# A change to a kernel

A Trainium2 kernel in raw Bass. Each change is traced through the code before it is run; then its result is given, and at the end why.

## The inputs

From the reference program:

~~~python
D_MODEL = 1024
BATCH = 1
SEQ = 256
DEPTH = 2
N_A = DEPTH // 2
N_B = DEPTH - N_A
HEAD_DIM = 64
CHUNK = 128
N_SG = 12
SG_WIDTH = N_SG * HEAD_DIM
DIL_PAIRS = ((128, 1), (512, 4), (2048, 16))
HEADS_PER_DIL = 4
N_DIL_HEADS = HEADS_PER_DIL * len(DIL_PAIRS)
DIL_Q_WIDTH = N_DIL_HEADS * HEAD_DIM
DIL_OUT_WIDTH = HEADS_PER_DIL * HEAD_DIM
N_MEM = 256
MEM_HEADS = 4
MEM_WIDTH = MEM_HEADS * HEAD_DIM
N_EXPERTS = 16
N_EXPERT_GROUPS = 4
EXPERTS_PER_GROUP = N_EXPERTS // N_EXPERT_GROUPS
TOP_K = 2
D_EXPERT = 1024
MOE_BLOCK = 128
ALPHA = (2 * DEPTH) ** 0.25
BETA = (8 * DEPTH) ** -0.25
LN_EPS = 1e-5
ATT_SCALE = 1.0 / math.sqrt(HEAD_DIM)
DEPTH_2 = 1
GRID_W = 64
MEM_LEN = 256
N_BRANCHES = 3
RET_HEADS = 4
RET_QK_DIM = 128
RET_V_DIM = 256
RET_CHUNK = 128
ROPE_BASE = 10000.0
NA_HEADS = 8
NA_HEAD_DIM = 64
NA_ROWS = 8
NA_COLS = 16
XA_HEADS = 4
XA_HEAD_DIM = 128
MOE_GROUPS = 4
MOE_EXPERTS_PER_GROUP = 4
MOE_TOP_K = 2
MOE_D_FF = 512
RMS_EPS = 1e-6
GN_EPS = 1e-5
def setup_inputs(seed=0):
    out = dict(first_inputs(seed))
    for name, value in second_inputs(seed + 1).items():
        if name != "x":
            out[name + "_2"] = value
    return out
def setup_inputs(seed=0):
    import zlib
    import numpy as np
    out = dict(_drawn_inputs(seed))
    spreads = {}
    factors = {'sg_ln_g': 8.0,
     'sg_ln_b': 2.734,
     'ret_norm_gain_2': 37.502,
     'na_rpb_2': 21.359,
     'g_mem_2': 8.0,
     'b_router_expert_2': 64.0,
     'g_final_2': 8.733,
     'g_ffn_2': 6.824,
     'b_router_group_2': 7.82}
    for name, (base, spread) in spreads.items():
        noise = np.random.default_rng([zlib.crc32(name.encode()), seed]).standard_normal(out[name].shape)
        drawn = base * np.exp(spread * noise) if base else spread * noise
        out[name] = jnp.asarray(drawn.astype(out[name].dtype))
    for name, factor in factors.items():
        out[name] = (out[name] * factor).astype(out[name].dtype)
    return out
~~~

## The kernel

This version passes the check below. Parts that the changes do not touch are left out, as marked.

~~~python
import math
import numpy as np
import concourse.bass as bass
from concourse import mybir
from concourse.alu_op_type import AluOpType as ALU
F32 = mybir.dt.float32
F32R = mybir.dt.float32r
I32 = mybir.dt.int32
ACT = mybir.ActivationFunctionType
AX = mybir.AxisListType
P = 128
T, D = 256, 1024
TC, DC = T // P, D // P
# ... lines 14 to 22 left out
N_EXP, N_GRP, PER_GRP = 16, 4, 4
# ... lines 24 to 27 left out
RING = 6
CHUNK = 4096
PIECE = CHUNK
RAW = RING
CAP = P // 2
LAST = (5, 5, 2)
MORE = T // CAP - 1
BANKS = 4
ROWS = 4
C_IDENT, C_FLIP, C_BEFORE, C_ONES, C_IOTA = 0, 128, 256, 384, 512
C_EARLIER, C_NAMASK, C_MHALF, C_ALPHA = 640, 656, 720, 728
C_ZERO = 856
C_N = 984
def constants():
    c = np.zeros((P, C_N), np.float32)
    c[:, C_IDENT:C_IDENT + P] = np.eye(P)
# ... lines 44 to 50 left out
    c[:, C_IOTA:C_IOTA + P] = np.arange(P)[None] % CAP
# ... lines 52 to 64 left out
    half = RET_QK // 2
# ... lines 66 to 75 left out
L0 = dict(memN=8960, memT=0, sgw=4096, swT=5632, u=7424, gv=8960, qmT=10496, oT=2048, p=11008, pT=12032, bs=14336)
L1 = dict(dist=8192, oT=1536, qT=2560, kT=4096, v=5632, qmT=7168)
L1_MEM = dict(p=(13568, 14080), pT=(15104, 7680))
L1_DIL = dict(p=(0, 9728), pT=(11264, 10496, 13568, 12800))
# ... lines 80 to 82 left out
XA = dict(H=0, mv=2048, qT=3072, gate=4096, p=6144, oT=7168, pT=0)
NA = dict(qT=3072, kT=6144, v=2048, gate=4096, p=11264, oT=7168, pT=0)
RET = dict(q=0, k=1024, qT=2048, kT=3072, v=4096, rg=6144, D=8192, sd=10240, tmp=11264, y=0, yT=4096, gate=2048)
W_AB, W_ROPE = 14336, 15360
W_CENTERED = 11520
W_RANK = 2816
# ... lines 89 to 95 stand in the diff
NORM_AT = {name: 2 * (n + 1) for n, name in enumerate(NORM_ORDER)}
def build(nc, a, out):
    from contextlib import ExitStack
    with ExitStack() as ctx:
        def sb(name, shape, dt=F32):
            return ctx.enter_context(nc.sbuf_tensor(name, shape, dt))
        ring = sb("ring", [P, RING, CHUNK])
        x_at = nc.sbuf_base
        x = sb("x", [P, TC, D])
        xT = sb("xT", [P, DC, T])
# ... lines 106 to 118 stand in the diff
        mem2 = [prm[:, 0, 1, :], mkv[:, 0].rearrange("p k n -> p (k n)")]
        wr = sb("wr", [P, DC, 16])
        wr2 = sb("wr2", [P, DC, 20])
        br = sb("br", [P, TC, 16])
        br2 = sb("br2", [P, TC, 20])
        dec = sb("dec", [P, 8])
        stats = sb("stats", [P, 8, 6])
        mv8 = sb("mv8", [P, 8, 2])
        var8 = sb("var8", [P, 8])
        rstd = sb("rstd", [P, 8])
        att_mx = sb("att_mx", [P, 64])
        att_nm = sb("att_nm", [P, 64])
        att_sum = sb("att_sum", [P, 64])
        att_rec = sb("att_rec", [P, 64])
        rt = sb("rt", [P, 13, 32])
        rsm = sb("rsm", [P, 16, 8])
        sel = sb("sel", [P, TC, N_EXP])
        gates = sb("gates", [P, TC, N_EXP])
        slot_main = sb("slot_main", [P, TC, N_EXP])
# ... lines 138 to 143 stand in the diff
        RB = {"v": psum[0:4], "a": psum[4:8]}
        sems = {}
        def S(name):
            if name not in sems:
                sems[name] = ctx.enter_context(nc.semaphore(name))
            return sems[name]
        def W(at, *shape):
            n = int(np.prod(shape))
            ap = work[:, at:at + n]
            if len(shape) == 1:
                return ap
            names = "abc"[:len(shape)]
            return ap.rearrange(f"p ({' '.join(names)}) -> p {' '.join(names)}", **dict(zip(names, shape)))
        ident = con[:, C_IDENT:C_IDENT + P]
        flip = con[:, C_FLIP:C_FLIP + P]
        before = con[:, C_BEFORE:C_BEFORE + P]
        ones = con[:, C_ONES:C_ONES + P]
        iota = con[:, C_IOTA:C_IOTA + P]
# ... lines 162 to 167 left out
        def cols(w, c0, n):
# ... lines 169 to 229 left out
        def plus(a, b):
            return a + b if not isinstance(a, int) else b + a
        class Pass:
            def __init__(self, wg, wu, wd, width, n0, slots, before, more, joining=()):
                self.wg, self.wu, self.wd, self.width, self.n0 = wg, wu, wd, width, n0
                self.group = 4 if width == 512 else 2
                self.slots, self.more = slots, more
                self.nq = D * width // (P * PIECE)
                self.cols = width // 2
                self.pieces = 3 * self.nq * N_EXP
                E = N_EXP
                order = []
                for k in range(RING + 1):
                    order += [RING + m for m, at in enumerate(joining) if at == k]
                    order += [(n0 + k) % RING] if k < RING else []
                latest = {place: k - len(order) for k, place in enumerate(order)}
                self.place, self.last, self.landed, uses = [], [], [], {m: sum(o.uses.get(m, 0) for o in before) for m in order}
                for i in range(self.pieces):
                    place = min((m for m in order if m < RING or i < AHEAD), key=latest.get)
                    self.last.append(latest[place])
                    latest[place] = i
                    uses[place] += 1
                    self.place.append(place)
                    self.landed.append(16 * uses[place])
                self.uses = {m: self.place.count(m) for m in order}
# ... lines 255 to 262 stand in the diff
                return S(("more_" if self.more else "moe_") + name)
            def base(self, p):
                return {k: self.before[k] if p is None else p * self.per[k] + self.before[k] for k in self.per}
            def skip(self, eng, names):
                for name in names.split():
                    eng.sem_inc(self.sem(name), MORE * self.per[name])
            def at(self, matrix, e, q):
                nq = self.nq
                if matrix == "gate":
                    return q if e == 0 else nq + 3 * nq * (e - 1) + nq + q
                if matrix == "up":
                    return nq + 3 * nq * e + q
# ... lines 275 to 280 stand in the diff
                per = DC // self.group
                to = xq[g % 2] if self.group == 4 else xe[:, g % 2]
                return to[:, part * per:(part + 1) * per, :]
            def token(self, e, c):
                at = e % self.group * CAP
                return (xq[e // 4 % 2] if self.group == 4 else xe[:, e // 2 % 2])[:, c, at:at + CAP]
            def room(self, i):
                return ring[:, self.place[i], :] if self.place[i] < RING else W(W_MORE_RING + (self.place[i] - RING) * CHUNK, CHUNK)
            def there(self, i, B):
                return self.sem("piece%d" % self.place[i]), plus(16 * (i // RAW + 1), B["piece"]) if self.more else self.landed[i]
            def again(self, eng, one):
                with eng.Fori(0, MORE) as p:
                    one(self, p, 0, N_EXP)
        phases, extras = [], []
# ... lines 295 to 318 left out
        def _(pe):
# ... lines 320 to 402 left out
            def scores(A, n, q, keys, bias=None):
                t, heads = A.pairs[n]
                width = A.width(n)
                for first in range(0, A.sources, A.together(n)):
# ... lines 407 to 411 left out
                    for g in range(first, min(A.sources, first + A.together(n))):
# ... lines 413 to 416 left out
                        last = [pe.matmul(o[a_], lhsT=q(heads[a_], t, g), rhs=keys(heads[a_], g)[:, 0:width], start=(bias is None), stop=True)
# ... lines 418 to 466 left out
            def drain(r, first=BANKS):
                for by in emptied[r][-BANKS:][:first]:
                    pe.wait_ge(*by)
            def by_tiles(ws, act, k, product, order=None, ready=None):
                done = {}
                for t in range(TC):
                    for half, w in enumerate(ws):
# ... lines 474 to 477 left out
            def keep(k, last):
                for t in range(TC):
                    for half in range(2):
                        by_rows = x[:, t, half * 512:(half + 1) * 512].rearrange("p (j n) -> p n j", j=ROWS)
                        ins = pe.matmul(psum[2 * t + half].rearrange("p (n j) -> p n j", j=ROWS), lhsT=alpha_ident, rhs=by_rows, start=False, stop=last)
                        if last:
                            ins.then_inc(phases[k].sem("scattered"), 1)
            def keep_first():
                acc = W(W_ACC, TC, 2, 512)
                for n in range(2 * TC):
                    pe.wait_ge(S("z_v"), 9 + n)
                    drain("v", n + 1)
                    pe.matmul(psum[n], lhsT=ident, rhs=acc[:, n // 2, n % 2, :], start=True, stop=False)
            def close(k):
                for n in range(2 * TC):
                    pe.matmul(psum[n], lhsT=zeros, rhs=con[:, 0:512], start=False, stop=True).then_inc(phases[k].sem("scattered"), 1)
# ... lines 494 to 502 stand in the diff
                    pe.wait_ge(sem("pick"), plus(TC * (g + 1), B["pick"]))
                    n, width = DC // ph.group, ph.group * CAP
                    terms = [(src, t) for t in range(TC) for src in ((x_hi, x_lo) if ph.group == 4 else (x,))]
                    for c in range(n):
                        at = (n * part + c) * P
                        for k, (src, t) in enumerate(terms):
                            ins = pe.matmul(to[:, c * width:(c + 1) * width], lhsT=src[:, t, at:at + P], rhs=pick[:, t, :],
                                            start=(k == 0), stop=(k == len(terms) - 1))
                    ins.then_inc(sem("gathered"), 1)
                def piece(matrix, e, q):
# ... lines 513 to 521 stand in the diff
                    for c in chunks:
                        q, b = divmod(c, per)
                        if b == 0:
                            piece(matrix, e, q)
                        w = ph.room(ph.at(matrix, e, q))[:, b * ph.width:(b + 1) * ph.width]
                        ins = in_halves(to, F, ph.token(e, c), w, c == 0, c == DC - 1)
                        if b == per - 1:
                            ins.then_inc(sem("used"), 1)
                def down(e):
                    for c in range(2 * F // P):
                        q, b = divmod(c, 4)
                        if b == 0:
                            w = piece("down", e, q).rearrange("p (b n) -> p b n", b=4)
# ... lines 535 to 541 stand in the diff
                    pe.wait_ge(sem("y"), plus(e + 1, B["y"]))
                    pe.wait_ge(sem("pickT"), plus(e + 1, B["pickT"]))
                    for t in range(TC):
                        for half in range(2):
                            rows_h = slice(half * CAP, (half + 1) * CAP)
                            ins = pe.matmul(psum[2 * t + half], lhsT=pickT[rows_h, t, :], rhs=y[rows_h, :],
# ... lines 548 to 553 stand in the diff
                        ins = pe.transpose(y_bank[:, c * P:(c + 1) * P], h[:, c * P:(c + 1) * P], ident)
                    ins.then_inc(sem("t_full"), 1)
                def turn_pick(e):
# ... lines 557 to 562 stand in the diff
                    if g < n_group:
                        pe.wait_ge(sem("xe"), plus(ph.group * g + part, B["xe"]))
                        gather(g, part, to)
                if first == 0 and ph.group == 4:
                    pe.wait_ge(S("x_lo"), TC)
                    gather(0, 0, m_bank)
                    gather(0, 1, y_bank)
                    gather(0, 2, u_bank)
                    pe.wait_ge(sem("xe"), plus(2, B["xe"]))
# ... lines 572 to 574 left out
                    pe.wait_ge(sem("xe"), plus(4, B["xe"]))
                    up("gate", g_bank, 0, range(4, DC))
                    gather_next(-1, y_bank)
                elif first == 0:
                    gather(0, 0, m_bank)
                    gather(0, 1, y_bank)
                    pe.wait_ge(sem("xe"), plus(1, B["xe"]))
# ... lines 582 to 589 stand in the diff
                        pe.wait_ge(sem("silu"), plus(e + 1, B["silu"]))
# ... lines 591 to 610 stand in the diff
                drain("a")
                for m, i in enumerate(ph.on_ring[-RING:]):
                    freed[ph.n0 + ph.chunks - RING + m] = (ph.sem("used"), ph.before["used"] + i + 1)
                early = N_EXP - LAST[k]
                experts(ph, None, 0, early)
                fills = pe.value_load(fullest[0:1, 0:1])
                if k < DEPTH:
                    with pe.If(fills > CAP):
                        experts(ph, None, early, N_EXP)
                        extras[k].again(pe, experts)
                        keep(k, True)
                    with pe.Else():
                        extras[k].skip(pe, "used gathered t_full pick_turned")
                        experts(ph, None, early, N_EXP, closing=True)
                else:
                    with pe.If(fills <= CAP):
                        extras[k].skip(pe, "used gathered t_full pick_turned")
                        experts(ph, None, early, N_EXP, closing=True)
                    with pe.Else():
                        experts(ph, None, early, N_EXP)
# ... lines 631 to 917 left out
        def _(act):
            took = [0]
            counted = {}
# ... lines 921 to 924 left out
            def step(ins):
                counted["act_step"] = counted.get("act_step", 0) + 1
                ins.then_inc(S("act_step"), 1)
                act.wait_ge(S("act_step"), counted["act_step"])
# ... lines 929 to 947 left out
            def weights(A, n):
                for a_ in range(2):
                    I = A.task(n, a_)
# ... lines 951 to 953 left out
                    act.activation(p, src, ACT.Exp, bias=att_mx[:, I:I + 1], scale=-1.0,
                                   accum_out=att_sum[:, I:I + 1]).then_inc(S("att_p"), 1)
            def turn_weights(A, n):
# ... lines 957 to 960 left out
                for first in range(0, blocks, 4):
                    m = min(4, blocks - first)
                    empty(pT[:, first:first + m, :].rearrange("p b k -> p (b k)"), "att_pT", n=m * P)
            def routed(k):
                act.wait_ge(S("logit_max"), k)
                e, lgt, nm, sm = rt[:, 1, :], rt[:, 0, :], rsm[:, 0, :], rsm[:, 1, :]
                if k < 3:
                    for c in range(TC):
                        act.activation(e[:, c * 16:(c + 1) * 16], lgt[:, c * 16:(c + 1) * 16], ACT.Exp, bias=nm[:, c:c + 1],
                                       accum_out=sm[:, c:c + 1]).then_inc(S("logit_exp"), 1)
                else:
                    act.activation(rt[:, 3, :], rt[:, 2, :], ACT.Exp).then_inc(S("logit_exp"), 1)
                    act.activation(rsm[:, 3, :], rsm[:, 2, :], ACT.Exp).then_inc(S("logit_exp"), 1)
# ... lines 974 to 980 stand in the diff
                    act.copy(ph.tokens(g, part), of.rearrange("p (c s) -> p c s", c=DC // ph.group)).then_inc(sem("xe"), 1)
                def gate(e):
                    act.wait_ge(sem("used"), plus(ph.at("gate", e, ph.nq - 1) + 1, B["used"]))
                    if e > 0:
                        act.wait_ge(sem("h"), plus(e, B["h"]))
                    act.activation(silu[:, 0:F], g_bank[:, 0:F], ACT.Silu).then_inc(sem("silu"), 1)
                if first == 0 and ph.group == 4:
                    tokens(0, 0, m_bank)
                    tokens(0, 1, y_bank)
                    tokens(0, 2, u_bank)
                    tokens(0, 3, m_bank)
                    gate(0)
                    tokens(1, 0, y_bank)
                elif first == 0:
                    tokens(0, 0, m_bank)
                    tokens(0, 1, y_bank)
                    tokens(1, 0, m_bank)
                    gate(0)
# ... lines 999 to 1012 stand in the diff
                act.wait_ge(S("slots"), k + 1)
                fills = act.value_load(fullest[0:1, 0:1])
                with act.If(fills > CAP):
# ... lines 1016 to 1022 stand in the diff
            turn(W(L0["memT"], DC, T), DC, "memT")
            empty(mkv[:, 0, 1, :], "mkv")
            turn(xT, DC, "xT")
            gv, u = W(L0["gv"], TC, SGW), W(L0["u"], 6, T)
            empty(W(L0["qmT"], 2, T), "qm", scale=-HD ** -0.5)
# ... lines 1028 to 1139 left out
            act.activation(lg[:, 1, :], lg[:, 0, :], ACT.Exp, scale=-1.0).then_inc(S("dec_exp"), 1)
# ... lines 1141 to 1164 left out
            empty(xT[:, 4:8, P:2 * P], "xT")
            took[0] += 2
            for c in range(TC):
                act.wait_ge(S("norm"), NORM_AT["ffn"] - TC + 1 + c)
                act.copy(x_hi[:, c, :], x[:, c, :]).then_inc(S("x_hi"), 1)
            routed(3)
            expert_layer(2)
            for c in range(TC):
                for half in range(2):
                    act.wait_ge(phases[2].sem("scattered"), 4 * 2 + 2 * c + half + 1)
                    act.activation(W(W_MORE_RING, TC, 2, 512)[:, c, half, :], psum[2 * c + half], ACT.Square,
                                   accum_out=att_sum[:, 2 * c + half:2 * c + half + 1]).then_inc(S("squared"), 1)
        @block.vector
        def _(dve):
            took = [0]
            counted = {"dve_step": 0, "centered": 0, "squared": 0, "rstd": 0, "att": 0, "sc": 0}
            def bank():
                took[0] += 1
                dve.wait_ge(S("v_full"), took[0])
# ... lines 1184 to 1188 left out
            def step(ins):
                counted["dve_step"] += 1
                ins.then_inc(S("dve_step"), 1)
                dve.wait_ge(S("dve_step"), counted["dve_step"])
            def steps(todo):
                for ins in todo:
                    counted["dve_step"] += 1
                    ins.then_inc(S("dve_step"), 1)
                dve.wait_ge(S("dve_step"), counted["dve_step"])
# ... lines 1198 to 1210 left out
            def variance(at, var, eps, scale=None):
                if scale is None:
                    dve.tensor_scalar(var8[:, at], var, eps, None, ALU.add).then_inc(S("var"), 1)
                else:
                    dve.tensor_scalar(var8[:, at], var, scale, eps, ALU.mult, ALU.add).then_inc(S("var"), 1)
            def wait_rstd():
                counted["rstd"] += 1
                dve.wait_ge(S("rstd"), counted["rstd"])
# ... lines 1219 to 1232 left out
            def layer_norm(src, dst, width, slot, params, measured=False, from_psum=False, tiles=range(TC), via=None):
                w = width // 2
                g, b = prm[:, slot, 0, 0:width], prm[:, slot, 1, 0:width]
                for c in tiles:
# ... lines 1237 to 1243 left out
                    if from_psum:
                        for half in range(2):
                            cs = slice(half * w, (half + 1) * w)
                            dve.scalar_tensor_tensor(out=dst[:, c, cs], in0=src(c, half), scalar=mv8[:, c, 0:1], in1=g[:, cs],
                                                     op0=ALU.subtract, op1=ALU.mult).then_inc(S("centered"), 1)
                        counted["centered"] += 2
                        dve.wait_ge(S("centered"), counted["centered"])
# ... lines 1251 to 1255 left out
                    if via is None:
                        dve.scalar_tensor_tensor(out=dst[:, c, :], in0=dst[:, c, :], scalar=rstd[:, c:c + 1], in1=b,
                                                 op0=ALU.mult, op1=ALU.add).then_inc(S("norm"), 1)
                    else:
                        to_rows(dst[:, c, :], via[:, c, :], rstd[:, c:c + 1], b, ALU.add)
            def halves(of, width):
                return lambda c, half: of[:, c, half * width // 2:(half + 1) * width // 2]
            def rms_norm(src, dst, g, ready=None, by_row=False):
                for c in range(TC):
                    counted["squared"] += 1
                    dve.wait_ge(S("squared"), counted["squared"])
# ... lines 1267 to 1275 left out
            def peaks(A, n, slopes=None, dist=None):
# ... lines 1277 to 1279 left out
                else:
# ... lines 1281 to 1284 left out
                    for first in range(0, A.sources, A.together(n)):
                        for a_ in range(2):
                            b = bank()
                            for g in range(first, min(A.sources, first + A.together(n))):
                                dve.scalar_tensor_tensor(out=src[a_][:, g * width:(g + 1) * width], in0=dist[:, g, t, 0:width],
                                                         scalar=slopes(g, heads[a_]), in1=b[:, (g - first) * width:(g - first + 1) * width],
                                                         op0=ALU.mult, op1=ALU.add).then_inc(S("att_sc"), 1)
                for a_ in range(2):
                    I = A.task(n, a_)
                    if A.sources > 1:
                        dve.wait_ge(S("att_sc"), A.scored[n, (A.sources - 1) // A.together(n) * A.together(n), a_])
                    dve.tensor_reduce(att_mx[:, I:I + 1], src[a_], AX.X, ALU.min).then_inc(S("att_nm"), 1)
            def normal(A, n):
                for a_ in range(2):
                    I = A.task(n, a_)
# ... lines 1300 to 1330 left out
            def slots(k):
# ... lines 1332 to 1336 left out
                def count():
                    dve.tensor_scalar(slot_more[:], r, -1.0, None, ALU.add)
                    step(dve.tensor_reduce(fullest_f[:], b[:, 32:48], AX.X, ALU.max))
                    dve.tensor_copy(fullest[:], fullest_f[:]).then_inc(S("slots"), 1)
# ... lines 1341 to 1372 left out
            def route_2(k):
# ... lines 1374 to 1376 left out
                dve.tensor_tensor(full, b[:, 0:40].rearrange("p (c e) -> p c e", c=TC), br2[:], ALU.add).then_inc(S("logits_read"), 1)
# ... lines 1378 to 1382 left out
                for c in range(TC):
                    todo.append(dve.tensor_scalar(rsm[:, 2, 4 * c:4 * c + 4], lgrp[:, c, :], rsm[:, 0, c:c + 1], None, ALU.subtract))
                    todo.append(dve.tensor_tensor(groups(rt[:, 2, 16 * c:16 * c + 16]), lexp[:, c],
                                                  rsm[:, 1, 4 * c:4 * c + 4].unsqueeze(2).to_broadcast([P, 4, 4]), ALU.subtract))
# ... lines 1387 to 1397 left out
                steps([dve.tensor_reduce(rsm[:, 7, 0:2], rt[:, 7, :].rearrange("p (c e) -> p c e", c=TC), AX.X, ALU.add),
                       dve.tensor_reduce(rsm[:, 8, 0:2], rsm[:, 3, :].rearrange("p (c g) -> p c g", c=TC), AX.X, ALU.add)])
                steps([dve.reciprocal(rsm[:, 9, 0:2], rsm[:, 7, 0:2]), dve.reciprocal(rsm[:, 10, 0:2], rsm[:, 8, 0:2])])
                steps(dve.tensor_scalar(gates[:, c, :], rt[:, 7, c * 16:(c + 1) * 16], rsm[:, 9, c:c + 1], rsm[:, 10, c:c + 1],
                                        ALU.mult, ALU.mult) for c in range(TC))
                return slots(k)
# ... lines 1404 to 1412 stand in the diff
                    shape = [P, ph.group, CAP]
                    for c in range(TC):
                        its = ph.slots[:, c, ph.group * g:ph.group * (g + 1)].unsqueeze(2).to_broadcast(shape)
                        dve.tensor_tensor(pick[:, c, :].rearrange("p (n s) -> p n s", s=CAP), iota[:, 0:CAP].unsqueeze(1).to_broadcast(shape), its,
                                          ALU.is_equal).then_inc(sem("pick"), 1)
                def mark_gated(e):
                    if e > 0:
                        dve.wait_ge(sem("pick_turned"), plus(e, B["pick_turned"]))
# ... lines 1421 to 1432 stand in the diff
                for e in range(first, end):
                    dve.wait_ge(sem("silu"), plus(e + 1, B["silu"]))
# ... lines 1435 to 1446 stand in the diff
                dve.wait_ge(S("slots"), k + 1)
                fills = dve.value_load(fullest[0:1, 0:1])
                with dve.If(fills > CAP):
# ... lines 1450 to 1456 stand in the diff
                    dve.wait_ge(phases[k].sem("scattered"), 4 * k + 2 * c + half + 1)
                    return psum[2 * c + half]
                return part
# ... lines 1460 to 1474 left out
            layer_norm(halves(gv, SGW), gv, SGW, 0, 32)
# ... lines 1476 to 1547 left out
            def join(gate_at):
# ... lines 1549 to 1551 left out
                for half in range(2):
                    for t in range(TC):
# ... lines 1554 to 1557 left out
                        else:
                            step(dve.tensor_tensor(gate[:, t, cs], b[:], gate[:, t, cs], ALU.mult))
                            dve.tensor_tensor(comb[:, t, cs], comb[:, t, cs], gate[:, t, cs], ALU.add).then_inc(S("joined_v"), 1)
# ... lines 1561 to 1595 left out
            def rotate(name, t):
# ... lines 1597 to 1604 left out
                dve.tensor_tensor(dd[:, :, 1, :], ts[2], ts[3], ALU.add).then_inc(S("rope_v"), 1)
                counted["rope"] = counted.get("rope", 0) + 1
                dve.wait_ge(S("rope_v"), counted["rope"])
# ... lines 1608 to 1630 left out
            for h in range(RET_HEADS):
                dve.scalar_tensor_tensor(out=Dm[:, h, :], in0=AB[:, 1, :], scalar=ls[:, 4 + h:5 + h], in1=Dm[:, h, :],
                                         op0=ALU.mult, op1=ALU.add).then_inc(S("ret_e"), 1)
# ... lines 1634 to 1649 left out
            steps([dve.bn_stats(stats[:, n, :], y[:, t, vs]) for n, (t, vs) in enumerate(cells)])
            steps([dve.bn_aggr(mv8[:, n, :], stats[:, n:n + 1, :]) for n in range(len(cells))])
            variance(slice(0, 8), mv8[:, :, 1], GN_EPS)
            steps(dve.scalar_tensor_tensor(out=y[:, t, vs], in0=y[:, t, vs], scalar=mv8[:, n, 0:1], in1=rg[:, t, vs],
                                           op0=ALU.subtract, op1=ALU.mult) for n, (t, vs) in enumerate(cells))
            wait_rstd()
            for n, (t, vs) in enumerate(cells):
                ins = dve.tensor_scalar(y[:, t, vs], y[:, t, vs], rstd[:, n:n + 1], None, ALU.mult)
                ins.then_inc(S("norm" if n % RET_HEADS == RET_HEADS - 1 else "dve_step"), 1)
                if n % RET_HEADS < RET_HEADS - 1:
                    counted["dve_step"] += 1
# ... lines 1661 to 1664 left out
            rms_norm(lambda c: acc[:, c, :], lambda c: x[:, c, :], prm[:, 1, 1, :], by_row=True)
            b = borrow()
            dve.tensor_copy(xT[:, 0:4, P:2 * P], b.rearrange("p (a b) -> p a b", a=4)).then_inc(S("xT_v"), 1)
            count = route_2(3)
            expert_layer(2, count)
            dve.wait_ge(S("prm0_in"), 112)
            for c in range(TC):
                counted["squared"] += 2
                dve.wait_ge(S("squared"), counted["squared"])
                step(dve.tensor_tensor(var8[:, c:c + 1], att_sum[:, 2 * c:2 * c + 1], att_sum[:, 2 * c + 1:2 * c + 2], ALU.add))
                variance(slice(c, c + 1), var8[:, c:c + 1], RMS_EPS, 1.0 / D)
                wait_rstd()
                for half in range(2):
                    cs = slice(half * 512, (half + 1) * 512)
                    ins = dve.scalar_tensor_tensor(out=x[:, c, cs], in0=psum[2 * c + half], scalar=rstd[:, c:c + 1], in1=prm[:, 0, 0, cs],
                                                   op0=ALU.mult, op1=ALU.mult)
                    ins.then_inc(S("norm" if half else "dve_step"), 1)
                counted["dve_step"] += 1
                dve.wait_ge(S("dve_step"), counted["dve_step"])
        @block.gpsimd
        def _(pool):
# ... lines 1686 to 1758 left out
            for h in range(NA_HEADS):
                pool.tensor_tensor(table[:, h], table[:, h], namask.unsqueeze(1).to_broadcast([P, 6, GRID_W]), ALU.add).then_inc(S("na_table"), 1)
# ... lines 1761 to 1764 left out
            for c in range(TC):
                pool.wait_ge(S("x_hi"), c + 1)
                pool.tensor_tensor(x_lo[:, c, :], x[:, c, :], x_hi[:, c, :].bitcast(F32), ALU.subtract).then_inc(S("x_lo"), 1)
            root("final")
        @block.sync
        def _(sp):
            sp.dma_start(ident, a["const"][:, C_IDENT:C_IDENT + P]).then_inc(S("ident_in"), 16)
# ... lines 1772 to 1784 left out
            def expert_stream(ph, p, first=0, end=N_EXP):
                sem, B = ph.sem, ph.base(p)
                def load(matrix, e, q):
                    i = ph.at(matrix, e, q)
                    if ph.last[i] >= 0:
                        sp.wait_ge(sem("used"), plus(ph.last[i] + 1, B["used"]))
# ... lines 1791 to 1801 left out
                    if i < ph.pieces - 1 or ph.more:
                        dst = ph.room(i).rearrange("p (b n) -> p b n", b=src.shape[1])
                        sp.dma_start(dst, src).then_inc(sem("piece%d" % ph.place[i]), 16)
                    else:
                        for half, name in enumerate(("piece%d" % ph.place[i], "tail")):
                            part = src[:, half] if src.shape[1] > 1 else src[:, 0, half * 2048:(half + 1) * 2048]
                            sp.dma_start(ph.room(i)[:, half * 2048:(half + 1) * 2048], part).then_inc(sem(name), 16)
# ... lines 1809 to 1818 left out
                if ph.more:
                    sp.wait_ge(sem("used"), plus(ph.per["used"], B["used"]))
                    sp.sem_inc(sem("loaded"), 1)
            for k, (s0, stream) in enumerate(zip(starts, (stream_0, stream_1, stream_2))):
# ... lines 1823 to 1831 left out
                sp.wait_ge(S("slots"), k + 1)
                fills = sp.value_load(fullest[0:1, 0:1])
                with sp.If(fills > CAP):
                    sp.wait_ge(ph.sem("used"), ph.before["used"] + ph.per["used"])
                    more.again(sp, expert_stream)
                with sp.Else():
                    for m in range(RAW):
                        sp.sem_inc(more.sem(f"piece{m}"), MORE * more.per["piece"])
# ... lines 1840 to 1862 left out
~~~

## The check

Each version is built for the chip and then run in the instruction-level simulator with its race detector on. The run must end, and the outputs must be finite and agree with the reference within bounds. A version can fail by a data race, a semaphore race, a deadlock, NaN or inf, wrong values, a read of memory that it has not written, or a refusal by the build. The simulator fills memory that was never written with NaN and refuses most reads of bytes that still belong to an earlier tile.

## Change 1, to the kernel above

~~~diff
--- before.py
+++ after.py
@@ -89,7 +89,8 @@
 W_MORE_RING = 3328
 MORE_RING = 3
 AHEAD = 40
-MOE = dict(h=0, silu=512, y=1024, hT=1536, pick=2048, pickg=2560, pickT=2816)
+MOE = dict(h=0, silu=512, y=1024, hT=1536, pick=2048, pickg=2304, pickT=2560)
+LAST_MOE = dict(h=0, silu=256, hT=512, pick=768, pickg=1280, pickT=1792, y_hi=2304)
 W_ACC = 0
 W_SQUARES = 2048
 NORM_ORDER = ["gv", "ln1_0", "ln2_0", "mem", "ln1_1", "ln2_1", "mix", "gn", "ffn", "final"]
@@ -106,13 +107,17 @@
         xe = xT[:].rearrange("p c t -> p (c t)").rearrange("p (b c s) -> p b c s", b=2, c=DC)
         mkv_at = nc.sbuf_base
         mkv = sb("mkv", [P, DEPTH, 2, 512])
+        prm_at = nc.sbuf_base
         prm = sb("prm", [P, 2, 2, D])
         con = sb("con", [P, C_N])
         work_at = nc.sbuf_base
         work = sb("work", [P, W_N])
         x_hi = nc.alloc_sbuf_tensor_at("x_hi", [P, TC, D], F32R, offset=mkv_at)
         x_lo = nc.alloc_sbuf_tensor_at("x_lo", [P, TC, D], F32R, offset=x_at)
-        pick_4 = nc.alloc_sbuf_tensor_at("pick_4", [P, TC, 4 * CAP], F32R, offset=work_at + 4 * MOE["pick"])
+        pick_4 = nc.alloc_sbuf_tensor_at("pick_4", [P, TC, 4 * CAP], F32R, offset=work_at + 4 * LAST_MOE["pick"])
+        pickT_2 = nc.alloc_sbuf_tensor_at("pickT_2", [P, 2, T], F32R, offset=work_at + 4 * LAST_MOE["pickT"])
+        y_hi = nc.alloc_sbuf_tensor_at("y_hi", [P, 2, 512], F32R, offset=work_at + 4 * LAST_MOE["y_hi"])
+        y_lo = nc.alloc_sbuf_tensor_at("y_lo", [P, 2, 512], F32R, offset=prm_at + 4 * D)
         memT2 = mkv[:].rearrange("p l k (c t) -> p (l k c) t", t=T)
         mk2 = prm[:, 0, 1, :].rearrange("p (c t) -> p c t", t=T)
         xq = [m.rearrange("p (c s) -> p c s", c=DC) for m in (xT[:].rearrange("p c t -> p (c t)"), prm[:, 1].rearrange("p k d -> p (k d)"))]
@@ -138,6 +143,7 @@
         slot_more = sb("slot_more", [P, TC, N_EXP])
         fullest = sb("fullest", [P, 1], I32)
         fullest_f = sb("fullest_f", [P, 1])
+        slot_gate = sb("slot_gate", [P, 2])
         lg = sb("lg", [P, 10, 8])
         psum_all = ctx.enter_context(nc.psum_tensor("psum", [P, 8, 512], F32))
         psum = [psum_all[:, i, :] for i in range(8)]
@@ -255,8 +261,10 @@
                 self.on_ring = [i for i, place in enumerate(self.place) if place < RING]
                 self.chunks = len(self.on_ring)
                 self.joined = max([i for i, place in enumerate(self.place) if place >= RING], default=-1) + 1
-                self.per = dict(used=self.pieces, silu=E, h=E, t_full=E, hT=E, y=E, pick=TC * E // self.group, pickg=2 * E, gathered=E, xe=E,
-                                pick_turned=E, pickT=E, scattered=4, shift=1, piece=16 * self.pieces // RAW, tail=16)
+                pairs = self.group == 4
+                self.lay = LAST_MOE if pairs else MOE
+                self.per = dict(used=self.pieces, silu=E, h=E, t_full=E, hT=E, y=2 * E if pairs else E, y_lo=2 * E, slot_gate=E // 2,
+                                pick=TC * E // self.group, pickg=2 * E, gathered=E, xe=E, pick_turned=E // 2 if pairs else E, pickT=E // 2 if pairs else E, scattered=4, shift=1, piece=16 * self.pieces // RAW, tail=16)
                 times = MORE if more else 1
                 self.before = {k: sum(o.per[k] for o in before) * times for k in self.per}
             def sem(self, name):
@@ -275,6 +283,8 @@
                 return nq + 3 * nq * e + (2 * nq if e < N_EXP - 1 else nq) + q
             def pick(self):
                 return pick_4 if self.group == 4 else W(MOE["pick"], TC, P)
+            def half_of(self, e, part):
+                return part ^ (e % 2) if self.group == 4 else part
             def burst(self, e):
                 return divmod(self.group + e + 1, self.group)
             def tokens(self, g, part):
@@ -494,9 +504,10 @@
             def experts(ph, p, first, end, closing=False):
                 sem, B = ph.sem, ph.base(p)
                 g_bank, u_bank, y_bank, m_bank = psum[4:8]
-                h, y, hT = W(MOE["h"], 512), W(MOE["y"], 512), W(MOE["hT"], 4, 2, CAP)
+                F = ph.cols
+                h, y, hT = W(ph.lay["h"], F), W(MOE["y"], 512), W(ph.lay["hT"], F // P, 2, CAP)
                 pick, pickg, pickT = ph.pick(), W(MOE["pickg"], TC, P), W(MOE["pickT"], TC, P)
-                F = ph.cols
+                pickg_2 = W(LAST_MOE["pickg"], TC, 2, P)
                 halves = range(DC // 2), range(DC // 2, DC)
                 n_group = N_EXP // ph.group
                 def gather(g, part, to):
@@ -513,9 +524,9 @@
                     i = ph.at(matrix, e, q)
                     pe.wait_ge(*ph.there(i, B))
                     return ph.room(i)
-                def in_halves(to, n, lhsT, w, first, last):
-                    for half in range(2):
-                        ins = pe.matmul(to[half * CAP:(half + 1) * CAP, 0:n], lhsT=lhsT, rhs=w[:, half * n:(half + 1) * n], start=first, stop=last)
+                def in_halves(to, n, lhsT, w, first, last, halves=(0, 1)):
+                    for part, half in enumerate(halves):
+                        ins = pe.matmul(to[part * CAP:(part + 1) * CAP, 0:n], lhsT=lhsT, rhs=w[:, half * n:(half + 1) * n], start=first, stop=last)
                     return ins
                 def up(matrix, to, e, chunks):
                     per = PIECE // ph.width
@@ -535,7 +546,7 @@
                         if b == 2 and ph.at("down", e, q) == ph.pieces - 1 and not ph.more:
                             pe.wait_ge(sem("tail"), 16 + B["tail"])
                         half, j = divmod(c, F // P)
-                        ins = in_halves(y_bank, 512, hT[:, j, half, :], w[:, b, :], c == 0, c == 2 * F // P - 1)
+                        ins = in_halves(y_bank, 512, hT[:, j, half, :], w[:, b, :], c == 0, c == 2 * F // P - 1, [ph.half_of(e, part) for part in range(2)])
                         if b == 3:
                             ins.then_inc(sem("used"), 1)
                 def scatter(e):
@@ -548,6 +559,16 @@
                                             start=(e == 0 and not ph.more and ph is not phases[-1]), stop=(e == N_EXP - 1 and closing))
                             if e == N_EXP - 1 and closing:
                                 ins.then_inc(sem("scattered"), 1)
+                def scatter_pair(p, last):
+                    pe.wait_ge(sem("pickT"), plus(p + 1, B["pickT"]))
+                    for k, half in enumerate((1, 0)):
+                        for src, there in ((y_hi, "y"), (y_lo, "y_lo")):
+                            pe.wait_ge(sem(there), plus(4 * p + 3 + k, B[there]))
+                            for t in range(TC):
+                                stop = last and src is y_lo
+                                ins = pe.matmul(psum[2 * t + half], lhsT=pickT_2[:, half, t * P:(t + 1) * P], rhs=src[:, half, :], start=False, stop=stop)
+                                if stop:
+                                    ins.then_inc(sem("scattered"), 1)
                 def turn_h(e):
                     pe.wait_ge(sem("h"), plus(e + 1, B["h"]))
                     for c in range(F // P):
@@ -557,6 +578,12 @@
                     pe.wait_ge(sem("pickg"), plus(2 * (e + 1), B["pickg"]))
                     for t in range(TC):
                         ins = pe.transpose(u_bank[:, t * P:(t + 1) * P], pickg[:, t, :], ident)
+                    ins.then_inc(sem("pick_turned"), 1)
+                def turn_pick_pair(p):
+                    pe.wait_ge(sem("pickg"), plus(4 * (p + 1), B["pickg"]))
+                    for half in range(2):
+                        for t in range(TC):
+                            ins = pe.transpose(u_bank[:, half * T + t * P:half * T + (t + 1) * P], pickg_2[:, t, half, :], ident)
                     ins.then_inc(sem("pick_turned"), 1)
                 def gather_next(e, to=m_bank):
                     g, part = ph.burst(e)
@@ -582,8 +609,12 @@
                     up("gate", g_bank, 0, halves[0])
                     gather_next(-1)
                     up("gate", g_bank, 0, halves[1])
+                pairs = ph.group == 4
                 for e in range(first, end):
-                    if e > 0:
+                    if e > 0 and pairs:
+                        pe.wait_ge(sem("pickT"), plus((e + 1) // 2, B["pickT"]))
+                        pe.wait_ge(sem("slot_gate"), plus((e + 1) // 2, B["slot_gate"]))
+                    elif e > 0:
                         pe.wait_ge(sem("pickT"), plus(e, B["pickT"]))
                     up("up", u_bank, e, range(DC))
                     if e < N_EXP - 1:
@@ -591,20 +622,29 @@
                         up("gate", g_bank, e + 1, halves[0])
                     if e == 1 and not ph.more:
                         drain("v")
-                    if e > 0:
+                    if e > 0 and not pairs:
                         scatter(e - 1)
+                    elif e > 0 and e % 2 == 0:
+                        scatter_pair(e // 2 - 1, False)
+                    elif e > 0:
+                        pe.wait_ge(sem("y_lo"), plus(2 * e, B["y_lo"]))
                     if e == N_EXP - 1 and closing and ph is not phases[-1]:
                         keep(phases.index(ph), False)
                     if e == 0 and ph.group == 4:
                         pe.wait_ge(sem("xe"), plus(5, B["xe"]))
                     turn_h(e)
-                    turn_pick(e)
+                    if not pairs:
+                        turn_pick(e)
+                    elif e % 2 == 0:
+                        turn_pick_pair(e // 2)
                     gather_next(e)
                     if e < N_EXP - 1:
                         up("gate", g_bank, e + 1, halves[1])
                     pe.wait_ge(sem("hT"), plus(e + 1, B["hT"]))
                     down(e)
-                if end == N_EXP:
+                if end == N_EXP and pairs:
+                    scatter_pair(N_EXP // 2 - 1, closing)
+                elif end == N_EXP:
                     scatter(N_EXP - 1)
             def expert_layer(k):
                 ph = phases[k]
@@ -974,7 +1014,7 @@
             def experts(ph, p, first, end):
                 sem, B = ph.sem, ph.base(p)
                 F = ph.cols
-                silu, y, hT, pickT = W(MOE["silu"], 512), W(MOE["y"], 512), W(MOE["hT"], 512), W(MOE["pickT"], T)
+                silu, y, hT, pickT = W(ph.lay["silu"], F), W(MOE["y"], 512), W(ph.lay["hT"], F), W(MOE["pickT"], T)
                 g_bank, u_bank, y_bank, m_bank = psum[4:8]
                 def tokens(g, part, of):
                     act.wait_ge(sem("gathered"), plus(ph.group * g + part + 1, B["gathered"]))
@@ -999,14 +1039,21 @@
                 for e in range(first, end):
                     act.wait_ge(sem("t_full"), plus(e + 1, B["t_full"]))
                     act.copy(hT[:, 0:F], y_bank[:, 0:F]).then_inc(sem("hT"), 1)
-                    act.wait_ge(sem("pick_turned"), plus(e + 1, B["pick_turned"]))
-                    act.copy(pickT, u_bank[:, 0:T]).then_inc(sem("pickT"), 1)
+                    if ph.group == 2:
+                        act.wait_ge(sem("pick_turned"), plus(e + 1, B["pick_turned"]))
+                        act.copy(pickT, u_bank[:, 0:T]).then_inc(sem("pickT"), 1)
                     if e + 1 < N_EXP - ph.group:
                         tokens(*ph.burst(e), m_bank)
                     if e < N_EXP - 1:
                         gate(e + 1)
                     act.wait_ge(sem("used"), plus(ph.at("down", e, ph.nq - 1) + 1, B["used"]))
-                    act.copy(y, y_bank).then_inc(sem("y"), 1)
+                    if ph.group == 2:
+                        act.copy(y, y_bank).then_inc(sem("y"), 1)
+                    else:
+                        act.wait_ge(sem("slot_gate"), plus(e // 2 + 1, B["slot_gate"]))
+                        for part in range(2):
+                            half, on = ph.half_of(e, part), slice(part * CAP, (part + 1) * CAP)
+                            act.activation(y_hi[on, half, :], y_bank[on, :], ACT.Copy, scale=slot_gate[on, half:half + 1]).then_inc(sem("y"), 1)
             def expert_layer(k):
                 early = N_EXP - LAST[k]
                 experts(phases[k], None, 0, early)
@@ -1016,7 +1063,7 @@
                     experts(phases[k], None, early, N_EXP)
                     extras[k].again(act, experts)
                 with act.Else():
-                    extras[k].skip(act, "silu hT y pickT xe")
+                    extras[k].skip(act, ("silu hT y xe" if k == 2 else "silu hT y pickT xe"))
                     experts(phases[k], None, early, N_EXP)
             def square(src, junk, c):
                 act.activation(junk, src, ACT.Square, accum_out=var8[:, c:c + 1]).then_inc(S("squared"), 1)
@@ -1404,9 +1451,10 @@
             def experts(ph, p, first, end, count=None):
                 sem, B = ph.sem, ph.base(p)
                 F = ph.cols
-                silu, h = W(MOE["silu"], 512), W(MOE["h"], 512)
+                silu, h = W(ph.lay["silu"], F), W(ph.lay["h"], F)
                 pick, pickg = ph.pick(), W(MOE["pickg"], TC, P)
-                u_bank = psum[5]
+                pickg_2 = W(LAST_MOE["pickg"], TC, 4, CAP)
+                u_bank, y_bank = psum[5:7]
                 def mark(g):
                     if g > 0:
                         dve.wait_ge(sem("gathered"), plus(ph.group * g, B["gathered"]))
@@ -1421,12 +1469,36 @@
                     for c in range(TC):
                         dve.tensor_scalar(pickg[:, c, :], iota, ph.slots[:, c, e:e + 1], gates[:, c, e:e + 1],
                                           ALU.is_equal, ALU.mult).then_inc(sem("pickg"), 1)
+                def mark_gated_pair(p):
+                    if p > 0:
+                        dve.wait_ge(sem("pick_turned"), plus(p, B["pick_turned"]))
+                    for e in (2 * p, 2 * p + 1):
+                        for c in range(TC):
+                            to = pickg_2[:, c, slice(0, 4, 3) if e % 2 == 0 else slice(1, 3), :]
+                            dve.tensor_scalar(to, iota.rearrange("p (k s) -> p k s", s=CAP), ph.slots[:, c, e:e + 1], gates[:, c, e:e + 1],
+                                              ALU.is_equal, ALU.mult).then_inc(sem("pickg"), 1)
+                def turned_pair(p):
+                    dve.wait_ge(sem("pick_turned"), plus(p + 1, B["pick_turned"]))
+                    both = u_bank.rearrange("p (k t) -> p k t", k=2)
+                    dve.tensor_scalar(pickT_2[:], both, 0.0, None, ALU.is_gt).then_inc(sem("pickT"), 1)
+                    if p > 0:
+                        dve.wait_ge(sem("y_lo"), plus(4 * p, B["y_lo"]))
+                    dve.tensor_reduce(slot_gate[:], both, AX.X, ALU.add).then_inc(sem("slot_gate"), 1)
+                def rest(e):
+                    for part in range(2):
+                        half, on = ph.half_of(e, part), slice(part * CAP, (part + 1) * CAP)
+                        dve.wait_ge(sem("y"), plus(2 * e + part + 1, B["y"]))
+                        dve.scalar_tensor_tensor(out=y_lo[on, half, :], in0=y_bank[on, :], scalar=slot_gate[on, half:half + 1],
+                                                 in1=y_hi[on, half, :].bitcast(F32), op0=ALU.mult, op1=ALU.subtract).then_inc(sem("y_lo"), 1)
                 if ph.more:
                     dve.tensor_scalar(slot_more[:], slot_more[:], -float(CAP), None, ALU.add).then_inc(sem("shift"), 1)
                     dve.wait_ge(sem("shift"), plus(1, B["shift"]))
                 if first == 0:
                     mark(0)
-                    mark_gated(0)
+                    if ph.group == 4:
+                        mark_gated_pair(0)
+                    else:
+                        mark_gated(0)
                     if count is not None:
                         count()
                     mark(1)
@@ -1435,12 +1507,18 @@
                     dve.wait_ge(sem("used"), plus(ph.at("up", e, ph.nq - 1) + 1, B["used"]))
                     j = F // P
                     dve.tensor_tensor(by_rows(h[:, 0:F], j), in_order(silu[:, 0:F], j), in_order(u_bank[:, 0:F], j), ALU.mult).then_inc(sem("h"), 1)
-                    if e < N_EXP - 1:
+                    if ph.group == 4 and e % 2 == 0:
+                        turned_pair(e // 2)
+                        if e < N_EXP - 2:
+                            mark_gated_pair(e // 2 + 1)
+                    elif ph.group == 2 and e < N_EXP - 1:
                         mark_gated(e + 1)
                     if (e + 2) % ph.group == 0 and e + 2 < N_EXP - ph.group:
                         mark((e + 2) // ph.group + 1)
+                    if ph.group == 4:
+                        rest(e)
                 if end == N_EXP:
-                    dve.wait_ge(sem("pick_turned"), plus(N_EXP, B["pick_turned"]))
+                    dve.wait_ge(sem("pick_turned"), plus(ph.per["pick_turned"], B["pick_turned"]))
             def expert_layer(k, count):
                 early = N_EXP - LAST[k]
                 experts(phases[k], None, 0, early, count)
@@ -1450,7 +1528,7 @@
                     experts(phases[k], None, early, N_EXP)
                     extras[k].again(dve, experts)
                 with dve.Else():
-                    extras[k].skip(dve, "h pick pickg shift")
+                    extras[k].skip(dve, "h pick pickg shift" + (" pickT slot_gate y_lo" if k == 2 else ""))
                     experts(phases[k], None, early, N_EXP)
             def summed(k):
                 def part(c, half):
~~~

### Trace

**1. The diff, hunk by hunk.**
- Offsets: `MOE` pick shrinks to 256 words, and pickg and pickT move down. New `LAST_MOE` serves the group-of-4 phase.
- Aliases: `pick_4` moves to word 768. New `pickT_2`, `y_hi` (work) and `y_lo` (at `prm_at + 4 * D`).
- `slot_gate` [P, 2] is added.
- `Pass.per`: y 32, y_lo 32, slot_gate 8, pick_turned 8 and pickT 8 for the pair phase. `half_of` is added.
- PE: `in_halves` takes a halves order; `scatter_pair` and `turn_pick_pair` are added; the waits before `up` and `turn_h` change.
- ACT: for pairs the pickT copy goes, and y becomes two gated half-bank writes to `y_hi`.
- DVE: `mark_gated_pair`, `turned_pair` and `rest` are added.
- The skip lists and the closing `pick_turned` wait change.

**2. Layout.** With `LAST_MOE` and F = 256: h 0–256, silu 256–512, hT 512–768 (2·2·64), pick 768–1280 (2·256), pickg 1280–1792 (2·2·128), pickT 1792–2304 (2·256), y_hi 2304–3328 (2·512). The end meets `W_MORE_RING = 3328` exactly. `MOE`: pick 2048–2304, pickg 2304–2560, pickT 2560–2816, each TC·P = 256 words. No overlap inside either map.

**3. Do pick and pickg now cover `W_ACC` 0–2048 while PE seeds from it?** `keep_first` reads acc[n] after `z_v` 9+n, and its result must survive in psum[0..3]. Its call is among the lines left out. The block-by-block `z_v` wait fits a call soon after acc is formed, ahead of routing, but no printed line places it. This stays open and is not used for the verdict.

**4. `y_lo` placement.** Offset 4·1024 bytes is 1024 words, so it occupies `prm[:, 0, 1, :]`, 1024 words. The final norm reads `prm[:, 0, 0, cs]`, and xq's second buffer is `prm[:, 1]`. Neither overlaps. The DMAs behind `prm0_in` are left out.

**5. Do the slots agree between pickg, y_bank and y_hi?** Even e writes pickg blocks 0 and 3: half 0 rows 0–63, half 1 rows 64–127. Odd e writes blocks 1 and 2: half 0 rows 64–127, half 1 rows 0–63. `part ^ (e % 2)` gives the same: e=0 part 0→half 0, part 1→half 1; e=1 part 0→half 1, part 1→half 0. So `pickT_2[:, half]` and `y_hi[:, half]` name the same expert on every row.

**6. u_bank.** `turn_pick_pair(0)` runs in trip e=0 after `turn_h(0)`, which waited for h, so u_bank has been read. It fills all 512 columns. `turned_pair(0)` reads them. At e=1, PE waits pickT ≥ 1 and slot_gate ≥ 1 before `up`. At e=2, 3//2 = 1; at e=3 both are 2; at e=15 both are 8. Each wait covers the preceding turn.

**7. Reuse of pickT_2, slot_gate and y_hi.** At e=2p, PE issues `scatter_pair(p-1)` before `turn_pick_pair(p)`. The Trainium skill's TensorE page says matmuls start and complete in program order, so `pick_turned` p+1 covers the old reads of `pickT_2`. Slot_gate is rewritten after y_lo ≥ 4p, and each y_lo followed the ACT y that used the gate. ACT rewrites `y_hi` after `used` of down(2p), which PE issues after that scatter.

**8. y_bank.** The next writer is `turn_h(e)`. Odd e waits y_lo ≥ 2e. Even e goes through `scatter_pair(e//2-1)`, whose last wait is 4p+4 = 2e. Both cover `rest(e-1)`. While DVE reads rows 0–63, ACT may read rows 64–127: these are different quadrants, which the PSUM page measured as clean. DVE takes one PSUM tensor and one SBUF tensor, and both start at partition 0 or at 64.

**9. The scatter waits within a pair.** y counts run 4p+1 (e even, half 0), 4p+2 (half 1), 4p+3 (e odd, half 1), 4p+4 (half 0). The loop `for k, half in enumerate((1, 0))` waits 4p+3 for half 1 and 4p+4 for half 0. Both are correct.

**10. In which order do the output banks finish, and who counts on it?** On the last pair, p=7 with closing, half 1 comes first: y_hi into psum[1] and psum[3], then y_lo into psum[1] (inc 1) and psum[3] (inc 2). Then half 0: y_hi into psum[0] and psum[2], then y_lo into psum[0] (inc 3) and psum[2] (inc 4). The two earlier phases left 8 on this semaphore. So 9 means psum[1] is final, 10 psum[3], 11 psum[0], 12 psum[2].

**11. The reader.** ACT, after `expert_layer(2)`, is unchanged: `act.wait_ge(phases[2].sem("scattered"), 4 * 2 + 2 * c + half + 1)` then `psum[2 * c + half]`. For c=0, half=0 it waits 9 and reads psum[0]; that bank is final only at 11. For c=1, half=0 it waits 11 and reads psum[2], final at 12. The old `scatter` finished its banks 0, 1, 2, 3, which matched this count.

**12. Does anything else order that read?** ACT's own last instruction before it is the second `y_hi` half, y = 4p+4, which only starts PE's half 0. PE's y_lo matmul into psum[0] additionally needs DVE's last `y_lo`, and ACT waits for none of that. At count 9 PE still has four half-0 matmuls to run on psum[0] and psum[2]. An ACT read of psum[0] is unordered with PE writes of the same bytes. The PSUM page names TensorE-write against ScalarE-read on one bank and quadrant as a collision.

**13. Which branch runs?** This order applies where `fills <= CAP`, with `closing=True`. If an expert exceeds 64 slots, `closing` is not set and the increments come from lines left out; `close(k)` is in bank order 0–3 and would match. The average load is 256·2/16 = 32, half of CAP, but the scaled router biases may skew it. The fill of the check's inputs cannot be computed here.

**14. Remaining places.** On the skip path pickT, slot_gate and y_lo move to DVE, and y stays on ACT, each with its own incrementing engine. The Copy activation with a per-partition scale has a form the ScalarE page allows (a [128,1] pointer operand).

**15. Weighing.** The pair bookkeeping closes; the bank order against the unchanged `scattered` thresholds does not. On the ordinary branch the race on psum[0] and psum[2] exists on every schedule, so a data race is the expected first failure. Wrong values would follow from the same line. A pass would require the overflow branch.

Verdict before the run: it fails with a data race (chance of passing: 12 in 100).

### Result

The version deadlocked.

~~~text
DeadlockException: Deadlock detected!
simulate(): machine quiescent with 11 timeline(s) still parked — deadlock:
  Core 0: DVE waits for ACT, ACT waits for DVE.
  The program has branches, so an instruction said to be still to come may never run.
  Core 0: DVE is stuck at I-14229 (TensorScalarPtr, kernel.py:1491): moe_y (Sem157) is 32 and must be >= 33. ACT I-12025 (Activation, kernel.py:1056) would add 1, but ACT is stuck at it; 35 more instructions would add to it.
  Core 0: ACT is stuck at I-12025 (Activation, kernel.py:1056): moe_slot_gate (Sem197) is 1 and must be >= 17. DVE I-14245 (TensorReduce, kernel.py:1486) would add 1, but comes 9 instructions after I-14229, where DVE is stuck; 7 more instructions would add to it.
  Core 0: PL is stuck at I-14959 (EventSemaphore, just before kernel.py:1811): var (Sem213) is 17 and must be >= 18. DVE I-14810 (TensorScalarPtr, kernel.py:1262) would add 1, but comes 317 instructions after I-14229, where DVE is stuck; 1 more instruction would add to it.
~~~

## Trying a fix

DVE waits in `rest(0)` for `moe_y` 33: 32 from the two earlier phases plus 1. ACT, which would supply it, waits for `moe_slot_gate` 17, while `turned_pair(0)` has added only 1. The target is `e // 2 + 1` = 1 plus `B["slot_gate"]` = 16. The new `Pass.per` line gives every phase `slot_gate=E // 2` and `y_lo=2 * E`, so two group-of-2 phases put 16 and 64 into `before`, although they never increment either semaphore. Both counts must be zero outside the pair phase; correcting `per` mends every wait and later base together. Only `y_lo` repeats the slip. Steps 10 to 12 also hold: banks finish 1, 3, 0, 2, against ACT's rising thresholds. Waiting for all four increments suits that order and the bank order of `close(k)`.

~~~diff
--- before.py
+++ after.py
@@ -264,5 +264,5 @@
                 pairs = self.group == 4
                 self.lay = LAST_MOE if pairs else MOE
-                self.per = dict(used=self.pieces, silu=E, h=E, t_full=E, hT=E, y=2 * E if pairs else E, y_lo=2 * E, slot_gate=E // 2,
+                self.per = dict(used=self.pieces, silu=E, h=E, t_full=E, hT=E, y=2 * E if pairs else E, y_lo=2 * E if pairs else 0, slot_gate=E // 2 if pairs else 0,
                                 pick=TC * E // self.group, pickg=2 * E, gathered=E, xe=E, pick_turned=E // 2 if pairs else E, pickT=E // 2 if pairs else E, scattered=4, shift=1, piece=16 * self.pieces // RAW, tail=16)
                 times = MORE if more else 1
@@ -1219,5 +1219,5 @@
             for c in range(TC):
                 for half in range(2):
-                    act.wait_ge(phases[2].sem("scattered"), 4 * 2 + 2 * c + half + 1)
+                    act.wait_ge(phases[2].sem("scattered"), 4 * 2 + 4)
                     act.activation(W(W_MORE_RING, TC, 2, 512)[:, c, half, :], psum[2 * c + half], ACT.Square,
                                    accum_out=att_sum[:, 2 * c + half:2 * c + half + 1]).then_inc(S("squared"), 1)
~~~

With zero base, ACT waits for `slot_gate` 1, which DVE has already given, and the `y_lo` waits count from 1. ACT's final reads then follow every closing matmul, and DVE's final reads follow ACT through `squared`. The skip of `extras[2]` keeps its counts of 8 and 32. The remaining risks are the move of `pick_4` into `W_ACC`, the left-out loads into `prm`, and the numerical bounds; none shows a printed contradiction, so a pass is more likely than not. Chance of passing: 73 in 100.

The patched version passed the check.

The pass confirms that the zero bases end the deadlock; the patched version was not run on a chip. The `per` edit cures that fault. The `scattered` edit was not run alone and over-orders: every read waits for 12, though at `closing` `psum[0]` is final at 11. Moving `scatter_pair`'s closing increments is another place for that repair. For the overflow branch the edit rests on left-out lines, since no printed line calls `close(k)`. "keeps its counts of 8 and 32" names per-pass counts: the skip adds 24 and 96.

## Why change 1 failed

`self.before` sums `o.per[k]` over the earlier passes, so an entry of `per` promises increments in each of them. Before the change, the counts that a phase waited on above a base were ones that both group sizes make. The new entries are made under `ph.group == 4` alone. On a chip the same waits would also be unsatisfiable, which the Trainium skill's page on debugging hangs lists as a usual cause of a hang (not run).

The trace in hindsight. Step 1 is where the fault was missed. It rightly records "y 32, y_lo 32, slot_gate 8" as the pair phase's counts, but passes over the earlier phases: the printed line gives `y` an `if pairs else E` and gives `y_lo` and `slot_gate` no condition at all. Steps 6 to 9 then use bare thresholds such as "slot_gate ≥ 1" and "y_lo ≥ 4p" without adding `B[...]`, so they close waits that cannot be met. Step 10 did add the base of 8, for `scattered`.

The bank order in steps 10 to 12 follows from the code. The deadlock stopped the failing version before that read, and the patched version already waits for all four increments, so no run shows the race. Step 15 ranked it first although ACT blocks at the phase's first expert. Its sentence that the pair bookkeeping closes is false, and so is the one that a pass would require the overflow branch, because ACT stops before either branch is reached.

To carry over. When a change adds a semaphore whose base is summed over earlier passes, compute that base from the per-pass table and check that each earlier pass really makes that many increments.
